# A change to a kernel

A Trainium2 kernel in raw Bass. Each change is traced through the code before it is run; then its result is given, and at the end why.

## The inputs

From the reference program:

~~~python
D_MODEL = 1024
BATCH = 1
SEQ = 256
DEPTH = 1
DEC_BATCH = 1
DEC_SEQ = 1024
PAST_LEN = 512
GRID_W = 64
HEAD_DIM = 128
N_HEADS = D_MODEL // HEAD_DIM
N_KV_HEADS = N_HEADS // 4
Q_BLOCK = 128
ROPE_THETA = 10000.0
ATTN_W = N_HEADS * HEAD_DIM
KV_W = N_KV_HEADS * HEAD_DIM
POOL_WINDOWS = (2, 4, 8, 16)
POOL_GROUPS = len(POOL_WINDOWS)
POOL_W = D_MODEL // 2
POOL_GC = POOL_W // POOL_GROUPS
IN_W = ATTN_W + 2 * KV_W + POOL_W + 2 * D_MODEL
N_EXP_GROUPS = 4
EXP_PER_GROUP = 4
N_EXPERTS = N_EXP_GROUPS * EXP_PER_GROUP
TOP_K = 2
D_EXPERT = 256
EPS = 1e-6
kernel_name = "hybrid_diffusion_prefix_gqa_pool_hiermoe_step"
_drawn_inputs = setup_inputs
def setup_inputs(seed: int = 0) -> dict:
    key = jax.random.key(seed)
    ks = jax.random.split(key, 26)
    f32 = jnp.float32
    nrm = lambda k, shape, s: jax.random.normal(k, shape, f32) * s
    return {
        'x_prompt': nrm(ks[0], (BATCH, SEQ, D_MODEL), 1.0),
        'x_sample': nrm(ks[1], (DEC_BATCH, DEC_SEQ, D_MODEL), 1.0),
        'cache_k': nrm(ks[2], (DEC_BATCH, DEPTH, PAST_LEN, N_KV_HEADS, HEAD_DIM), 1.0),
        'cache_v': nrm(ks[3], (DEC_BATCH, DEPTH, PAST_LEN, N_KV_HEADS, HEAD_DIM), 1.0),
        'c': nrm(ks[4], (DEC_BATCH, D_MODEL), 1.0),
        'c_ctx': nrm(ks[5], (D_MODEL,), 1.0),
        'norm1_g': 1.0 + nrm(ks[6], (DEPTH, D_MODEL), 0.02),
        'norm2_g': 1.0 + nrm(ks[7], (DEPTH, D_MODEL), 0.02),
        'w_ada': nrm(ks[8], (DEPTH, D_MODEL, 6 * D_MODEL), 0.5 * D_MODEL ** -0.5),
        'b_ada': nrm(ks[9], (DEPTH, 6 * D_MODEL), 0.02),
        'w_in': nrm(ks[10], (DEPTH, D_MODEL, IN_W), D_MODEL ** -0.5),
        'q_norm_g': 1.0 + nrm(ks[11], (DEPTH, HEAD_DIM), 0.02),
        'k_norm_g': 1.0 + nrm(ks[12], (DEPTH, HEAD_DIM), 0.02),
        'w_pool': nrm(ks[13], (DEPTH, POOL_GROUPS, POOL_GC, POOL_GC), POOL_GC ** -0.5),
        'pool_scale': 1.0 + nrm(ks[14], (DEPTH, POOL_W), 0.02),
        'w_branch_a': nrm(ks[15], (DEPTH, ATTN_W, D_MODEL), ATTN_W ** -0.5),
        'w_branch_b': nrm(ks[16], (DEPTH, POOL_W, D_MODEL), POOL_W ** -0.5),
        'w_out': nrm(ks[17], (DEPTH, D_MODEL, D_MODEL), D_MODEL ** -0.5),
        'w_router_group': nrm(ks[18], (DEPTH, D_MODEL, N_EXP_GROUPS), D_MODEL ** -0.5),
        'w_router_expert': nrm(ks[19], (DEPTH, D_MODEL, N_EXPERTS), D_MODEL ** -0.5),
        'w_exp_gate': nrm(ks[20], (DEPTH, N_EXPERTS, D_MODEL, D_EXPERT), D_MODEL ** -0.5),
        'w_exp_up': nrm(ks[21], (DEPTH, N_EXPERTS, D_MODEL, D_EXPERT), D_MODEL ** -0.5),
        'w_exp_down': nrm(ks[22], (DEPTH, N_EXPERTS, D_EXPERT, D_MODEL), D_EXPERT ** -0.5),
        'final_norm_g': 1.0 + nrm(ks[23], (D_MODEL,), 0.02),
    }
def setup_inputs(seed=0):
    import zlib
    import numpy as np
    out = dict(_drawn_inputs(seed))
    spreads = {}
    factors = {'cache_k': 8.0,
     'cache_v': 8.0,
     'norm1_g': 2.887,
     'norm2_g': 5.567,
     'q_norm_g': 8.0,
     'k_norm_g': 3.092,
     'pool_scale': 8.0,
     'final_norm_g': 2.902}
    for name, (base, spread) in spreads.items():
        noise = np.random.default_rng([zlib.crc32(name.encode()), seed]).standard_normal(out[name].shape)
        drawn = base * np.exp(spread * noise) if base else spread * noise
        out[name] = __import__('jax').numpy.asarray(drawn.astype(out[name].dtype))
    for name, factor in factors.items():
        out[name] = (out[name] * factor).astype(out[name].dtype)
    return out
~~~

## The kernel

This version passes the check below. Parts that the changes do not touch are left out, as marked.

~~~python
from collections import namedtuple
from contextlib import ExitStack
import numpy as np
import concourse.bass as bass
from concourse import mybir
ALU = mybir.AluOpType
ACT = mybir.ActivationFunctionType
AX = mybir.AxisListType
F32 = mybir.dt.float32
F32R = mybir.dt.float32r
I32 = mybir.dt.int32
P = 128
D = 1024
CTX, LAT, PAST = 256, 1024, 512
TOK = CTX + LAT
TILES = TOK // P
CTX_TILES = CTX // P
KC = D // P
HEADS, KV, HD = 8, 2, 128
# ... lines 20 to 23 left out
EG, EPG, NE, FE = 4, 4, 16, 256
# ... lines 25 to 28 left out
QUAD = 32
# ... lines 30 to 36 left out
HOME, T = 2, 108
FILLS = -(-TOK // T)
HOMES = HOME * NE
WHOLE = float(3 << 22)
SPARE = max(min(k * -(-(TOK - HOME * T) // T), (2 * TOK - (HOME * T - T + 1) * k) // T) for k in range(1, NE + 1))
SLOTS = HOMES + SPARE
# ... lines 43 to 46 left out
    def step(self, ins):
        ins.then_inc(self.sem, 1)
        self.n += 1
        self.eng.wait_ge(self.sem, self.extra + self.n)
# ... lines 51 to 55 left out
def build(nc, io, last_block=99):
    with ExitStack() as ctx:
        base = (nc.sbuf_base + 31) // 32 * 32
        def at(name, shape, dt, off):
            return nc.alloc_sbuf_tensor_at(name, shape, dt, offset=base + off)
# ... lines 61 to 65 left out
        KB = 1024
        RA, RHL, RKV, RW, RS, RC = 0, 40 * KB, 120 * KB, 176 * KB, 200 * KB, 205 * KB
        psum = ctx.enter_context(nc.psum_tensor("psum", [P, 4096], F32))
# ... lines 69 to 73 left out
        ident = small("ident", [P, P])
# ... lines 75 to 86 left out
        rstd = small("rstd", [P, TILES])
        rt = small("rt", [P, TILES])
# ... lines 89 to 127 left out
        sq = [at(f"sq{j}", [P, TOK], F32, RKV + (40 + 5 * j) * KB) for j in range(2)]
# ... lines 129 to 159 left out
        AUX = (3072, 3584)
# ... lines 161 to 173 left out
        with nc.Block() as block:
# ... lines 175 to 457 left out
            def _(act):
# ... lines 459 to 479 left out
                def split(n, j):
                    act.wait_ge(s["w_in0"], 16 * (n + 1))
                    act.wait_ge(s[f"mm{j}"], n)
                    nc.scalar.copy(w_hi[j][:], w_raw[:, :, j * P:(j + 1) * P]).then_inc(s[f"w_hi{j}"], 1)
# ... lines 484 to 528 left out
                def q_sums_out():
# ... lines 530 to 532 left out
                    turned = psum[:, AUX[1]:AUX[1] + 3 * P].rearrange("p (r c h) -> p c r h", c=4, h=QUAD)
                    nc.scalar.copy(q_ss[:, 0:6, :].rearrange("p (c r) h -> p c r h", r=3), turned[:, 0:2, :, 0:HEADS]).then_inc(s["qs_in"], 1)
                    nc.scalar.copy(q_ss[:, 6:10, :].rearrange("p (c r) h -> p c r h", r=2), turned[:, 2:4, 0:2, 0:HEADS]).then_inc(s["qs_in"], 1)
                def root(n, j):
                    act.wait_ge(s["ss_mm"], 2 * n + j + 1)
                    act.wait_ge(s["rs_mm"], j)
                    nc.scalar.activation(rt[:], psum[:, par_sets[j] + TOK:par_sets[j] + TOK + TILES], ACT.Sqrt,
                                         bias=eps[:], scale=1.0 / HD).then_inc(s["rt_sq"], 1)
# ... lines 541 to 570 left out
                def short_exp(z):
                    act.wait_ge(s["s_neg_max"], z + 1)
                    act.wait_ge(s["s_turned"], 2 * z)
                    for g in range(GRP):
                        nc.scalar.activation(sprob[:, g, :], psum[:, AUX[0] + CTX * g:AUX[0] + CTX * (g + 1)], ACT.Exp,
                                             bias=short_nmax[:, g:g + 1], scale=q_tab[:, z % 2, z // 2, 0, g:g + 1], accum_out=short_sum[:, g:g + 1]).then_inc(s["s_exped"], 1)
# ... lines 577 to 616 left out
            def _(pool):
                def split(n, j):
                    pool.wait_ge(s[f"w_hi{j}"], n + 1)
                    nc.gpsimd.tensor_tensor(w_lo[j][:], w_raw[:, :, j * P:(j + 1) * P], w_hi[j][:], ALU.subtract).then_inc(s[f"w_lo{j}"], 1)
# ... lines 621 to 662 left out
            def _(dve):
# ... lines 664 to 832 left out
                with dve.Fori(0, Q_PAIRS) as i:
                    own.enter(i, 12)
                    for j in range(2):
# ... lines 836 to 838 left out
                        dve.sem_inc(s["q_fin"], 1)
                    own.leave(Q_PAIRS)
                for j in range(2):
                    norm_rope(4, j, kraw[j][:], lambda a, b: kraw[j][a:b, CTX:TOK])
                    dve.sem_inc(s["k_fin"], 1)
# ... lines 844 to 853 left out
                def short_norm(z):
                    dve.wait_ge(s["s_exped"], GRP * (z + 1))
                    own.step(nc.vector.reciprocal(short_inv[:], short_sum[:]))
                    nc.vector.tensor_tensor(sprob[:], sprob[:], short_inv[:].unsqueeze(2).broadcast_to([P, GRP, CTX]), ALU.mult).then_inc(s["s_normed"], 1)
# ... lines 858 to 896 left out
        merged = at("merged", [P, KC, TOK], F32, RA)
# ... lines 898 to 903 left out
        x1 = at("x1", [P, TILES, D], F32, RHL)
# ... lines 905 to 911 stand in the diff
        w_scaled = at("w_scaled", [P, 2, KC, QUAD], F32, RS)
# ... lines 913 to 917 left out
        logits = at("logits", [P, TILES, NR], F32, RHL + 43 * KB)
        for n in ("b_hi b_lo a_hi a_lo wo_hi wo_lo at_hi at_lo pl_hi pl_lo rows_ps rows_r rows_st mmB mmA b_out a_out a_in0 a_in1 ga_in merged last "
                  "mh ml mmO o_gated o_x1 sq rt turned x1T parts parts_r logit cst_ps consts wr w_scaled casts h2 h2_st0 h2_st1").split():
            s["m_" + n] = sem("b3_" + n)
        b_in = [sem(f"b3_b_in{q}") for q in range(4)]
        landed = [sem(f"b3_landed{t}") for t in range(TILES)]
        GB_IN, WO_IN = 16, 32
        X_IN = [48] * KC + [16] * (TILES - KC)
        Y_IN = [n + 16 for n in X_IN]
# ... lines 927 to 931 left out
        def row_of(name, q):
            a = 2 * ROW_AT[name]
            return io["rows"][a:a + 2 * KC, :].rearrange("(c q) n -> q c n", q=2)[q:q + 1].broadcast_to([P, KC, P])
# ... lines 935 to 960 left out
        def over_units(eng, prologue, step, epilogue, own=None, per=0, merge_weights=lambda: None):
# ... lines 962 to 1027 left out
        id_sum = routed("id_sum", [P, HOMES])
        trash = routed("trash", [P, HOMES])
        assert r_at[0] <= RC
        k_at = [RHL + 56 * KB]
        def kept(name, shape, dt):
            k_at[0] += (4 * int(np.prod(shape[1:])) + 31) // 32 * 32
            return at(name, shape, dt, k_at[0] - (4 * int(np.prod(shape[1:])) + 31) // 32 * 32)
        ids = kept("ids", [P, SLOTS], I32)
# ... lines 1036 to 1042 stand in the diff
        n_tiles, ends = (kept(n, [P, NE], F32) for n in ("n_tiles", "ends"))
        assert k_at[0] <= RHL + 60 * KB
# ... lines 1045 to 1049 left out
        for n in "g_max e_sum e_dif e_w mask ranks onehot ids_ps weights_ps rows dve_c".split():
# ... lines 1051 to 1058 left out
        xT = [at(f"xT{q}", [P, KC, 4 * T], F32R, (RW + 8 * KB, RHL + 60 * KB)[q]) for q in range(2)]
        yst = [at(f"yst{j}", [P, D], F32, RHL + (40 + 4 * j) * KB) for j in range(2)]
        yst_last = at("yst_last", [P, D], F32, RA + 36 * KB)
        gu_x, gu_s = ([at(f"{n}{c}", [P, 2, 2 * T], F32, RHL + o * KB + 1728 * c) for c in range(2)] for n, o in (("gu_x", 74), ("gu_s", 48)))
        sig, hid = ([at(f"{n}{c}", [P, 2 * T], F32, RHL + o * KB + 896 * c) for c in range(2)] for n, o in (("sig", 52), ("hid", 54)))
        hid_hi = [at(f"hid_hi{q}", [P, 2, 2 * T], F32R, (RS + 2 * KB, RHL + 78 * KB)[q]) for q in range(2)]
        hid_lo = [at(f"hid_lo{q}", [P, 2, 2 * T], F32R, (RW + 22 * KB, RS)[q]) for q in range(2)]
        x_s = at("x_s", [P, KC, T], F32, RW + 8 * KB)
        sig_s, hid_s = (at(n, [P, 2, P], F32, RHL + o * KB) for n, o in (("sig_s", 48), ("hid_s", 49)))
        hidT_s = at("hidT_s", [P, 2, T], F32, RHL + 50 * KB)
        x_row = [kept(f"x_row{j}", [P, 1], I32) for j in range(2)]
        y_row = [kept(f"y_row{j}", [P, 1], I32) for j in range(2)]
        w_gu = io["w_gu"].rearrange("(e p) (c k n) -> e p c k n", p=P, k=KC, n=2 * P)
        w_dn = io["w_dn"].rearrange("(e p) (k n) -> e p k n", p=P, n=D)
        XT_PS, GU_PS, HT_PS, Y_PS = 2048, ((0, 512), (1024, 1536)), 1024, 3072
        def at_start(e, r):
            return isinstance(e, int) and e < 2 and r
        def turned_at(o):
# ... lines 1077 to 1087 stand in the diff
        def over_experts(eng, step, own=None, per=0):
            step(0, 0)
# ... lines 1090 to 1099 left out
        def last_rows(e, r):
            return not more(e, 1) and r == 1
        def later(e, n):
            return not isinstance(e, int) or e >= n
        def more(e, n):
            return not isinstance(e, int) or e + n < NE
# ... lines 1106 to 1109 left out
        def if_spare(eng, body):
            n = eng.value_load(n_spare[0:1, 0:1], min_val=0, max_val=SPARE)
# ... lines 1112 to 1124 stand in the diff
            def _(sp):
                sp.dma_start(io["gates"][2 * GATE_PAIRS], gst_late[0][:]).then_inc(s["c_st"], 16)
# ... lines 1127 to 1129 left out
                sp.wait_ge(s["a_scored"], 3 * GRP)
                for q in range(4):
# ... lines 1132 to 1140 stand in the diff
                for k in range(2, 4):
                    sp.dma_start(pool_raw[k][:], io["poolT"][k]).then_inc(loaded[k], 16)
                def load_gb(c):
                    sp.wait_ge(s["m_at_hi"], c + 1)
                    sp.wait_ge(s["m_at_lo"], c + 1)
                    sp.dma_start(merged[:, c, :], io["gates"][KC + c]).then_inc(landed[c], 16)
# ... lines 1147 to 1159 left out
                def load_wo(k):
                    sp.dma_start(wo_raw[k][:], io["w_out"][k]).then_inc(landed[k], 16)
                def load_x(t):
                    sp.dma_start(x1[:, t, :], io["x"][t]).then_inc(landed[t], 16)
                def load_row(name, dst, q):
                    sp.dma_start(dst[q][:], row_of(name, q)).then_inc(row_in[name, q], 16)
# ... lines 1166 to 1171 stand in the diff
                load_b(4)
# ... lines 1173 to 1213 left out
                for t in range(TILES):
# ... lines 1215 to 1219 left out
                                sp.dma_start(gu_raw[e][:, c], w_gu[e:e + 1, :, c].rearrange("o p k n -> p (o k) n")).then_inc(s[f"e_gu_in{e}{c}"], 16)
# ... lines 1221 to 1226 stand in the diff
                def load_dn(e, q):
                    sp.wait_ge(s["e_down"], 2 * e - 2)
                    sp.dma_start(dn_raw[q][:], w_dn[bass.ds(e, 1)].rearrange("o p k n -> p (o k) n")).then_inc(s[f"e_dn_in{q}"], 16)
                def step(e, q):
                    if more(e, 2):
                        load_gu(e + 2, q, 0)
                        load_gu(e + 2, q, 1)
                    if later(e, 1) and more(e, 1):
                        load_dn(e + 1, 1 - q)
                sp.wait_ge(s["r_rows"], 5)
                for q in range(2):
# ... lines 1238 to 1252 stand in the diff
                def split(x, w=None):
                    if not isinstance(x.u, int) or x.u > 1:
                        pool.wait_ge(s["a_scored"], 12 * x.u - 12)
                    if w:
                        pool.wait_ge(s["a_t_lo1"], uses(w, 1) + 1)
                    q = qT[:, x.kv * GRP:(x.kv + 1) * GRP, bass.ds(x.tok, P)]
                    pass_wait(pool)
                    nc.gpsimd.tensor_copy(q_hi[x.par][:], q).then_inc(s["a_q_hi_r"], 1)
                    pool.wait_ge(s["a_q_hi_r"], x.u)
                    if w:
                        pool.wait_ge(s["a_t_lo1"], uses(w, 2) + 1)
                    pass_wait(pool)
                    nc.gpsimd.tensor_copy(q_row[x.par][:], rows_of_q(x)).then_inc(s["a_q_row"], 1)
                    pass_wait(pool)
                    nc.gpsimd.tensor_tensor(q_lo[x.par][:], q, q_hi[x.par][:], ALU.subtract).then_inc(s["a_q_lo_r"], 1)
                def step(w, x, n, second=False):
                    if n is not None:
                        split(n, w)
# ... lines 1271 to 1275 left out
                for j in range(2):
                    pool.wait_ge(s["r_rows"], j + 1)
                    pass_wait(pool)
                    nc.gpsimd.indirect_dma_start(xg[j][0:T, :], None, io["h2d"], bass.IndirectOffsetOnAxis(x_row[j][0:T, :], 0)).then_inc(s[f"e_xg{j}"], 16)
# ... lines 1280 to 1287 left out
                def add_y(e, r):
                    if not last_rows(e, r):
                        pool.wait_ge(s["e_y"], 2 * e + r + 1)
                    rows, at_row = (yst_last, x_row[1]) if last_rows(e, r) else (yst[r], y_row[r])
                    own.step(nc.gpsimd.tensor_copy(at_row[0:T, :], out_ids[0:T, bass.ds(2 * e + r, 1)]))
                    if last_rows(e, r):
                        pool.wait_ge(s["e_y"], 2 * e + r + 1)
                    pass_wait(pool)
                    nc.gpsimd.indirect_dma_start(io["y_sum"], bass.IndirectOffsetOnAxis(at_row[0:T, :], 0), rows[0:T, :], None,
                                                 bounds_check=TOK - 1, oob_is_err=False, compute_op=ALU.add).then_inc(s["e_xg1" if last_rows(e, r) else f"e_y_st{r}"], 16)
                def step(e, q):
                    if more(e, 2):
                        load_x(e + 2, 0)
                        load_x(e + 2, 1)
                    if later(e, 1):
                        add_y(e - 1, 0)
                        add_y(e - 1, 1)
                pool.wait_ge(s["a_fill"], 16 * TILES)
                pool.wait_ge(s["r_rows"], 4)
# ... lines 1307 to 1316 left out
                def body():
                    pool.wait_ge(s["e_down"], 2 * NE)
                    nc.gpsimd.dma_start(route[:], io["route"]).then_inc(s["o_in"], 16)
                    pool.wait_ge(s["r_rows"], 6)
# ... lines 1321 to 1339 left out
                pool.sem_inc(s["f_all"], 1)
            @block.tensor
            def _(pe):
# ... lines 1343 to 1404 left out
                def step(w, x, n, second=False):
                    for g in range(GRP):
                        block_(w, g)
                        if g < GRP - 1:
                            head(x, g + 1)
                    if n is not None:
                        head(n, 0)
                    tail(w)
# ... lines 1413 to 1576 left out
                def gate_up(e, q, c):
# ... lines 1578 to 1584 left out
                    else:
                        pe.wait_ge(s["r_rows"], 5)
# ... lines 1587 to 1595 left out
                def down(e, q, r):
# ... lines 1597 to 1601 left out
                    if later(e, 1) and o:
                        pe.wait_ge(s["e_y"], 2 * e + r)
                    elif r and o:
                        pe.wait_ge(s["e_y"], 1)
# ... lines 1606 to 1610 left out
                    mm.then_inc(s["e_down"], 1)
                def step(e, q):
                    if later(e, 2) and more(e, 1):
                        turn(e + 1, 0)
                    gate_up(e, q, 0)
                    if not later(e, 2):
                        turn(e + 1, 0)
                    if later(e, 1):
                        down(e - 1, 1 - q, 0)
                    if more(e, 1):
                        turn(e + 1, 1)
                    gate_up(e, q, 1)
                    if later(e, 1):
                        down(e - 1, 1 - q, 1)
# ... lines 1625 to 1631 left out
                def body():
                    pe.wait_ge(s["r_onehot"], 5)
                    pe.wait_ge(s["e_y"], 2 * NE)
# ... lines 1635 to 1640 left out
                    with pe.Fori(0, SPARE) as i:
# ... lines 1642 to 1651 left out
                        for c in range(2):
                            mm = pe.transpose(psum[:, HT_PS + c * T:HT_PS + (c + 1) * T], hid_s[0:T, c, :], ident[0:T, 0:T])
                        mm.then_inc(s["o_hid_turned"], 1)
                        pe.wait_ge(s["o_hidT"], i + 1)
                        for h in range(2):
                            for c in range(2):
                                mm = pe.matmul(psum[0:T, Y_PS + 512 * h:Y_PS + 512 * (h + 1)], hidT_s[:, c, :], dn_raw[0][:, c, 512 * h:512 * (h + 1)],
# ... lines 1659 to 1685 stand in the diff
                    if g == 0 and (not isinstance(x.u, int) or x.u > 1):
# ... lines 1687 to 1690 left out
                    nc.scalar.activation(prob[x.par][:, g, 0:x.keys], psum[:, scores_at(x, g):scores_at(x, g) + x.keys], ACT.Exp, bias=nmax[:, x.par, g:g + 1],
                                         scale=q_row[x.par][:, 0, g:g + 1], accum_out=esum[:, x.par, g:g + 1]).then_inc(s["a_exped"], 1)
# ... lines 1693 to 1703 left out
                def step(w, x, n, second=False):
                    for g in range(GRP):
                        high(w, 3 * g + 1)
                        high(w, 3 * g + 2)
                        if g < GRP - 1:
                            high(w, 3 * g + 3)
                            head(x, g + 1)
                        if second:
                            v_high(1, g)
                    row(w)
                    if n is not None:
                        head(n, 0)
                    high(x, 0)
                def prologue():
                    act.sem_inc(s["a_row"], 1)
# ... lines 1719 to 1760 left out
                for c in range(KC):
                    act.wait_ge(landed[c], WO_IN)
# ... lines 1763 to 1775 left out
                for t in range(TILES):
# ... lines 1777 to 1780 left out
                    nc.scalar.activation(h2[t % 2][:], x1[:, t, :], ACT.Square, accum_out=ssq[:, t:t + 1]).then_inc(s["m_sq"], 1)
                    act.wait_ge(s["m_sq"], t + 1)
                    nc.scalar.activation(rstd[:, t:t + 1], ssq[:, t:t + 1], ACT.Sqrt, bias=eps[:], scale=1.0 / D).then_inc(s["m_rt"], 1)
# ... lines 1784 to 1800 left out
                def x_high(e, q, r):
                    act.wait_ge(s["e_turned"], 2 * e + r + 1)
                    if later(e, 2):
                        act.wait_ge(s["e_gu"], 2 * e - 2)
                    nc.scalar.copy(xT[q][:, :, r * T:(r + 1) * T].rearrange("p (b k) t -> p b k t", b=2),
                                   turned_at(Y_PS if at_start(e, r) else XT_PS)).then_inc(s["e_x_hi"], 1)
# ... lines 1807 to 1812 left out
                def from_low(e, c):
# ... lines 1814 to 1816 left out
                    nc.scalar.copy(gu_x[c][:], products(c)[:, :, 2 * T:4 * T]).then_inc(s["e_gu_x"], 1)
                def sigmoid(e, c):
                    act.wait_ge(s["e_gu_s"], 2 * e + c + 1)
                    if later(e, 1):
                        act.wait_ge(s["e_hid"], 2 * e + c - 1)
                    nc.scalar.activation(sig[c][:], gu_s[c][:, 0, :], ACT.Sigmoid).then_inc(s["e_sig"], 1)
                def hidden_high(e, q, c):
                    act.wait_ge(s["e_hid"], 2 * e + c + 1)
# ... lines 1825 to 1865 stand in the diff
                        nc.scalar.copy(x_s[:].rearrange("p (b k) t -> p b k t", b=2), x_turned).then_inc(s["o_xT"], 1)
                        act.wait_ge(s["o_gu"], i + 1)
                        nc.scalar.activation(sig_s[0:T], gate, ACT.Sigmoid).then_inc(s["o_sig"], 1)
# ... lines 1869 to 1884 stand in the diff
                        nc.scalar.activation(rstd[:, t - 1:t + 1], ssq[:, t - 1:t + 1], ACT.Sqrt, bias=eps[:], scale=1.0 / D).then_inc(s["f_rt"], 1)
            @block.vector
            def _(dve):
# ... lines 1888 to 1899 left out
                def low(x, c):
                    b, g = c % 3, c // 3
                    dve.wait_ge(s[f"a_t_hi{b}"], uses(x, g) + 1)
                    nc.vector.tensor_tensor(pT_lo[b][g % 2][:], psum[:, TP + 512 * b:TP + 512 * b + 512], pT_hi[b][g % 2][:],
                                            ALU.subtract).then_inc(s[f"a_t_lo{b}"], 1)
# ... lines 1905 to 1914 left out
                def v_low(kv, g):
                    v = split_rows(kv, g)
                    dve.wait_ge(s["a_v_hi"], GRP * kv + g + 1)
                    nc.vector.tensor_tensor(v_lo[v], vals[v], v_hi[v], ALU.subtract).then_inc(s["a_v_lo"], 1)
                def step(w, x, n, second=False):
                    for g in range(GRP):
                        low(w, 3 * g + 1)
                        if g < GRP - 1:
                            head(x, g + 1)
                        elif n is not None:
                            head(n, 0)
                        low(w, 3 * g + 2)
                        if g < GRP - 1:
                            low(w, 3 * g + 3)
                        if second:
                            v_low(1, g)
                    inverse_sums(x)
                    out(w)
                    low(x, 0)
# ... lines 1934 to 1942 left out
                def pool_low(k):
                    dve.wait_ge(s["m_pl_hi"], k + 1)
                    nc.vector.tensor_tensor(pool_lo[:, k, :], pool_raw[k][:], pool_hi[:, k, :], ALU.subtract).then_inc(s["m_pl_lo"], 1)
# ... lines 1946 to 1953 left out
                def merge_weights():
                    for q in range(2):
                        dve.wait_ge(s["m_b_hi"], q + 1)
                        nc.vector.tensor_tensor(wb_lo[q][:], wb_raw[q][:], wb_hi[q][:], ALU.subtract).then_inc(s["m_b_lo"], 1)
# ... lines 1958 to 1991 left out
                def gated(c, g, w):
# ... lines 1993 to 2050 left out
                def choose(a, b):
# ... lines 2052 to 2084 left out
                    dve.sem_inc(s["r_e_dif"], 1)
# ... lines 2086 to 2089 left out
                def home_rows(a, b):
# ... lines 2091 to 2102 left out
                    for c in range(2):
# ... lines 2104 to 2106 left out
                        if part or c:
                            dve.sem_inc(s["r_onehot"], 1)
# ... lines 2109 to 2137 left out
                for j in range(2):
                    ts(x_row[j][0:T, :], psum[0:T, IDS + j:IDS + j + 1], -1.0, 0.0, ALU.add, ALU.max).then_inc(s["r_rows"], 1)
                own.step(nc.vector.tensor_copy(id_sum[0:T, :], psum[0:T, IDS:IDS + HOMES]))
                dve.sem_inc(s["r_rows"], 1)
# ... lines 2142 to 2152 left out
                own.step(ts(ids[0:T, 0:HOMES], id_sum[0:T, :], -1.0, 0.0, ALU.add, ALU.max))
                own.step(nc.vector.tensor_copy(ranks[:, EARLY:TILES], rank))
                dve.wait_ge(s["r_ranks"], 3)
                count_ps = psum[:, COUNTS:COUNTS + TILES * NE].rearrange("p (t e) -> p e t", e=NE)
                own.step(nc.vector.reduce_sum(count[:], count_ps, AX.X))
# ... lines 2158 to 2163 stand in the diff
                    own.step(nc.vector.reduce_sum(n_tiles[:], fills[:], AX.X))
                    own.step(tt(sums[:], tabs["upto"].rearrange("p (e f) -> p e f", f=NE), n_tiles[:].unsqueeze(1).broadcast_to([P, NE, NE]), ALU.mult))
                    own.step(nc.vector.reduce_sum(ends[:], sums[:], AX.X))
                    own.step(nc.vector.tensor_copy(n_spare[:], ends[:, NE - 1:NE]))
# ... lines 2168 to 2173 stand in the diff
                    dve.wait_ge(s["e_x_hi"], 2 * e + r + 1)
                    hi, lo = (xT[q][:, :, (r + d) * T:(r + d + 1) * T].rearrange("p (b k) t -> p b k t", b=2) for d in (0, 2))
                    tt(lo, turned_at(Y_PS if at_start(e, r) else XT_PS), hi, ALU.subtract).then_inc(s["e_x_lo"], 1)
                def gu_low(e, q, c):
                    dve.wait_ge(s["e_gu_hi"], 2 * e + c + 1)
                    tt(gu_lo[q][:, c], gu_raw[q][:, c], gu_hi[q][:, c], ALU.subtract).then_inc(s["e_gu_lo"], 1)
                def dn_low(e, q):
                    dve.wait_ge(s["e_dn_hi"], e + 1)
                    tt(dn_lo[q][:], dn_raw[q][:], dn_hi[q][:], ALU.subtract).then_inc(s["e_dn_lo"], 1)
                def hidden(e, c):
# ... lines 2184 to 2186 left out
                    tt(gu_s[c][:], products(c)[:, :, 0:2 * T], gu_x[c][:], ALU.add).then_inc(s["e_gu_s"], 1)
                    dve.wait_ge(s["e_gu_s"], 2 * e + c + 1)
                    tt(gu_s[c][:, 1, :], gu_s[c][:, 1, :], gu_s[c][:, 0, :], ALU.mult).then_inc(s["e_prod"], 1)
                    dve.wait_ge(s["e_sig"], 2 * e + c + 1)
                    dve.wait_ge(s["e_prod"], 2 * e + c + 1)
                    if later(e, 1):
                        dve.wait_ge(s["e_hid_lo"], 2 * e + c - 1)
                    tt(hid[c][:], gu_s[c][:, 1, :], sig[c][:], ALU.mult).then_inc(s["e_hid"], 1)
# ... lines 2195 to 2200 stand in the diff
                    if more(e, 1):
                        gu_low(e + 1, 1 - q, 0)
                    if not later(e, 1):
                        x_low(1, 1, 0)
# ... lines 2205 to 2210 stand in the diff
                        gu_low(e + 1, 1 - q, 1)
                    else:
# ... lines 2213 to 2218 stand in the diff
                x_low(0, 0, 0)
                x_low(0, 0, 1)
# ... lines 2221 to 2226 stand in the diff
                    own.step(tt(starts[:], ends[:], n_tiles[:], ALU.subtract))
                    own.step(ts(starts[:], starts[:], float(HOMES - HOME), None, ALU.add))
# ... lines 2229 to 2253 left out
                    dve.sem_inc(s["r_onehot"], 1)
# ... lines 2255 to 2257 left out
                    own.step(ts(owner[:], owner[:], float(NE - 1), float(P), ALU.min, ALU.mult))
                    own.step(tt(owner[:], owner[:], tabs["row"].broadcast_to([P, SPARE]), ALU.add))
                    own.step(nc.vector.tensor_copy(wrow[:], owner[:]))
                    dve.wait_ge(s["r_ids_ps"], 2)
                    own.step(nc.vector.tensor_copy(id_sum[0:T, 0:SPARE], psum[0:T, IDS_S:IDS_S + SPARE]))
                    own.step(ts(ids[0:T, HOMES:SLOTS], id_sum[0:T, 0:SPARE], -1.0, 0.0, ALU.add, ALU.max))
                    own.step(nc.vector.scalar_tensor_tensor(trash[0:T, 0:SPARE], id_sum[0:T, 0:SPARE], 0.0, tabs["trash"][0:T, HOMES:SLOTS], ALU.is_equal, ALU.mult))
# ... lines 2265 to 2270 stand in the diff
                        dve.wait_ge(s["o_sig"], i + 1)
# ... lines 2272 to 2283 stand in the diff
                def finish(t):
                    r, a, b = rstd[:, t:t + 2], nsq[:, t:t + 2], ntmp[:, t:t + 2]
                    dve.wait_ge(s["f_sq"], t + 2)
                    own.step(ts(a, ssq[:, t:t + 2], 1.0 / D, EPS, ALU.mult, ALU.add))
                    dve.wait_ge(s["f_rt"], t // 2 + 1)
                    own.step(nc.vector.reciprocal(r, r))
                    own.step(nc.vector.scalar_tensor_tensor(b, r, -0.5, a, ALU.mult, ALU.mult))
# ... lines 2291 to 2310 stand in the diff
ROUTE_W = sum(w for _, w in ROUTE_TABLES)
# ... lines 2312 to 2377 left out
    io = {name: nc.dram_tensor("in_" + name, a.shape, f32, kind="ExternalInput").ap() for name, a in arrays.items()}
    for name, shape in (("y", (TOK, D)), ("out_k", (KV, HD, CTX)), ("out_v", (KV, HD, CTX))):
        io[name] = nc.dram_tensor(name, shape, f32, kind="ExternalOutput").ap()
    for name, shape in (("gates", (2 * KC, P, TOK)), ("poolT", (4, P, TOK)), ("rows", (14 * KC, P)), ("csd", (2, D)), ("h2d", (TOK, D)), ("y_sum", (TOK, D))):
        io[name] = nc.dram_tensor(name, shape, f32).ap()
# ... lines 2383 to 2386 left out
~~~

## The check

Each version is built for the chip and then run in the instruction-level simulator with its race detector on. The run must end, and the outputs must be finite and agree with the reference within bounds. A version can fail by a data race, a semaphore race, a deadlock, NaN or inf, wrong values, a read of memory that it has not written, or a refusal by the build. The simulator fills memory that was never written with NaN and refuses most reads of bytes that still belong to an earlier tile.

## Change 1, to the kernel above

~~~diff
--- before.py
+++ after.py
@@ -905,7 +905,9 @@
         gt1_row, m2_row, sh2_row = ([at(f"{n}{q}", [P, KC, P], F32, RHL + (o + 4 * q) * KB) for q in range(2)]
                                     for n, o in (("gt1_row", 40), ("m2_row", 48), ("sh2_row", 56)))
         h2 = [at(f"h2_{j}", [P, D], F32, RHL + (64 + 4 * j) * KB) for j in range(2)]
-        gt2_row = [at(f"gt2_row{q}", [P, KC, P], F32, RA + (16 + 4 * q) * KB) for q in range(2)]
+        gt2_row = [at(f"gt2_row{q}", [P, KC, P], F32, o) for q, o in enumerate((RA + 16 * KB, RHL + 8 * KB))]
+        gt2_lat = gt2_row[1][:].rearrange("p k n -> p (k n)")
+        gate_w = [at(f"gate_w{j}", [P, D], F32, RHL + (12 + 4 * j) * KB) for j in range(2)]
         x1T = at("x1T", [P, KC, P], F32, RHL + 72 * KB)
         route = at("route", [P, ROUTE_W], F32, RHL + 76 * KB)
         w_route = at("w_route", [P, KC, NR], F32, RHL + 79 * KB + 256)
@@ -1036,7 +1038,7 @@
         wrow = kept("wrow", [P, SPARE], I32)
         n_spare = kept("n_spare", [P, 1], I32)
         out_ids = kept("out_ids", [P, SLOTS], I32)
-        w_slot = kept("w_slot", [P, SLOTS], F32)
+        w_slot, w_lat, w_ctx = (kept(n, [P, SLOTS], F32) for n in ("w_slot", "w_lat", "w_ctx"))
         w_top = kept("w_top", [P, 2, TILES], F32)
         chosen = kept("chosen", [P, 2, TILES, NE], F32)
         ranks = kept("ranks", [P, TILES, NE], F32)
@@ -1077,11 +1079,11 @@
             return psum[:, o:o + 1024].rearrange("p (b n) -> p b n", n=512)[:, :, 0:4 * T].rearrange("p b (k t) -> p b k t", t=T)
         x_turned = turned_at(XT_PS)
         for n in ("pool_c xg0 xg1 turned x_hi x_lo gu_in00 gu_in01 gu_in10 gu_in11 dn_in0 dn_in1 gu_hi gu_lo dn_hi dn_lo "
-                  "gu gu_x gu_s prod sig hid hid_hi hid_lo down y y_st0 y_st1").split():
+                  "gu gu_x gu_s prod sig hid hid_hi hid_lo down gate_in gate_w y y_st0 y_st1").split():
             s["e_" + n] = sem("b5_" + n)
         for n in "rows final all".split():
             s["f_" + n] = sem("b6_" + n)
-        for n in "pool_c in turned xT gu sig hid_s hid hid_turned hidT down y y_st".split():
+        for n in "pool_c in turned xT gu sig hid_s hid hid_turned hidT gate_w down y y_st".split():
             s["o_" + n] = sem("b5b_" + n)
         def products(c):
             return psum[:, GU_PS[c][0]:GU_PS[c][0] + 1024].rearrange("p (h n) -> p h n", n=512)
@@ -1112,13 +1114,11 @@
             with eng.If(n > 0):
                 body()
         y = [at(f"y_{t}", [P, D], F32, RKV + 4 * t * KB) for t in range(TILES)]
-        BY_PE = (0, 1, 2, 3, 4, 6, 8)
-        BY_DVE = [t for t in range(TILES) if t not in BY_PE]
         def total(t):
-            return psum[:, 1024 * (BY_PE.index(t) % 4):1024 * (BY_PE.index(t) % 4) + D] if t in BY_PE else x1[:, t, :]
+            return x1[:, t, :] if t < CTX_TILES else y[t][:]
         final_g = at("final_g", [P, D], F32, RA + 24 * KB)
         junk = [at(f"junk{j}", [P, D], F32, RA + (28 + 4 * j) * KB) for j in range(2)]
-        for n in "clear gated sum summed sq rt normed st dve_c".split():
+        for n in "gated summed sq rt normed st dve_c".split():
             s["f_" + n] = sem("b6_" + n)
         with nc.Block() as block:
             @block.sync
@@ -1132,9 +1132,9 @@
                     sp.dma_start(wb_raw[q][:], io["w_merge_b"][q]).then_inc(b_in[q], 16)
                 sp.dma_start(pool_raw[1][:], io["poolT"][1]).then_inc(loaded[1], 16)
                 sp.wait_ge(s["a_zero"], 1)
-                for t in range(TILES):
+                for t in range(CTX_TILES):
                     sp.dma_start(io["y_sum"][t * P:(t + 1) * P, :], stage[:, 0:D]).then_inc(s["a_fill"], 16)
-                sp.wait_ge(s["a_fill"], 16 * TILES)
+                sp.wait_ge(s["a_fill"], 16 * CTX_TILES)
                 sp.dma_start(pool_raw[0][:], io["poolT"][0]).then_inc(loaded[0], 16)
                 for b in range(3):
                     sp.wait_ge(s[f"a_turned{b}"], GRP * 15)
@@ -1166,6 +1166,8 @@
                 def store_h2(t):
                     sp.wait_ge(s["m_h2"], t + 1)
                     sp.dma_start(io["h2d"][t * P:(t + 1) * P, :], h2[t % 2][:]).then_inc(s[f"m_h2_st{t % 2}"], 16)
+                    if t >= CTX_TILES:
+                        sp.dma_start(io["y_sum"][t * P:(t + 1) * P, :], x1[:, t, :]).then_inc(s["a_fill"], 16)
                 load_gb(0)
                 load_gb(1)
                 load_gb(2)
@@ -1221,6 +1223,8 @@
                     store_h2(t)
                 for j in range(2):
                     sp.wait_ge(s[f"m_h2_st{j}"], 8 * TILES)
+                sp.wait_ge(s["a_fill"], 16 * TILES)
+                sp.dma_start(gt2_row[1][:], row_of("gt2", 1)).then_inc(s["e_gate_in"], 16)
                 def load_gu(e, q, c):
                     sp.wait_ge(s["e_gu"], 2 * e + c - 3)
                     sp.dma_start(gu_raw[q][:, c], w_gu[bass.ds(e, 1), :, c].rearrange("o p k n -> p (o k) n")).then_inc(s[f"e_gu_in{q}{c}"], 16)
@@ -1238,15 +1242,14 @@
                     sp.dma_start(dn_raw[q][:], w_dn[q:q + 1].rearrange("o p k n -> p (o k) n")).then_inc(s[f"e_dn_in{q}"], 16)
                 over_experts(sp, step)
                 sp.wait_ge(s["e_gu"], 2 * NE)
-                for q in range(2):
-                    sp.dma_start(gt2_row[q][:], row_of("gt2", q)).then_inc(s["f_rows"], 16)
+                sp.dma_start(gt2_row[0][:], row_of("gt2", 0)).then_inc(s["f_rows"], 16)
                 sp.dma_start(final_g[:], io["final_g"].broadcast_to([P, D])).then_inc(s["f_final"], 16)
                 sp.wait_ge(s["f_all"], 1)
                 for t in range(TILES):
                     sp.dma_start(y[t][:], io["y_sum"][t * P:(t + 1) * P, :]).then_inc(landed[t], 16)
                 for t in range(TILES):
                     sp.wait_ge(s["f_normed"], t + 1)
-                    sp.dma_start(io["y"][t * P:(t + 1) * P, :], x1[:, t, :]).then_inc(s["f_st"], 16)
+                    sp.dma_start(io["y"][t * P:(t + 1) * P, :], total(t)).then_inc(s["f_st"], 16)
                 sp.wait_ge(s["f_st"], 16 * TILES)
             @block.gpsimd
             def _(pool):
@@ -1659,27 +1662,6 @@
                                                start=(c == 0), stop=(c == 1))
                         mm.then_inc(s["o_down"], 1)
                 if_spare(pe, body)
-                def residual(t):
-                    n = BY_PE.index(t)
-                    if n >= 4:
-                        pe.wait_ge(s["f_normed"], BY_PE[n - 4] + 1)
-                    for h in (0, 512):
-                        pe.matmul(total(t)[:, h:h + 512], ident[:], x1[:, t, h:h + 512], start=True, stop=False)
-                def join(t):
-                    pe.wait_ge(s["f_gated"], t + 1)
-                    for h in (0, 512):
-                        mm = pe.matmul(total(t)[:, h:h + 512], ident[:], y[t][:, h:h + 512], start=False, stop=True)
-                    mm.then_inc(s["f_sum"], 1)
-                pe.wait_ge(s["e_y"], 2 * NE)
-                pe.wait_ge(s["f_clear"], 1)
-                for n, t in enumerate(BY_PE[0:4]):
-                    if n == 2:
-                        pe.wait_ge(s["f_all"], 1)
-                    residual(t)
-                for n, t in enumerate(BY_PE):
-                    join(t)
-                    if 3 <= n < len(BY_PE) - 1:
-                        residual(BY_PE[n + 1])
             @block.scalar
             def _(act):
                 def head(x, g):
@@ -1825,41 +1807,45 @@
                     if later(e, 2):
                         act.wait_ge(s["e_down"], 2 * e - 2)
                     nc.scalar.copy(hid_hi[q][:, c, :], hid[c][:]).then_inc(s["e_hid_hi"], 1)
-                def y_out(e, r):
-                    act.wait_ge(s["e_down"], 2 * e + r + 1)
-                    if later(e, 1) and not last_rows(e, r):
-                        act.wait_ge(s[f"e_y_st{r}"], 16 * e)
-                    o = Y_PS if more(e, 1) else (Y_PS, 0)[r]
-                    nc.scalar.mul((yst_last if last_rows(e, r) else yst[r])[0:T, :], psum[0:T, o:o + D], w_slot[0:T, bass.ds(2 * e + r, 1)]).then_inc(s["e_y"], 1)
+                def gate_weights(e, r):
+                    if not later(e, 1) and r == 0:
+                        act.wait_ge(s["e_gate_in"], 16)
+                        act.wait_ge(s["r_rows"], 5)
+                    if later(e, 1):
+                        act.wait_ge(s["e_y"], 2 * e + r - 1)
+                    i = bass.ds(2 * e + r, 1)
+                    nc.scalar.activation(gate_w[r][0:T, :], gt2_lat[0:T, :], ACT.Identity, bias=w_ctx[0:T, i], scale=w_lat[0:T, i]).then_inc(s["e_gate_w"], 1)
                 def step(e, q):
                     if later(e, 1) and more(e, 1):
                         x_high(e + 1, 1 - q, 0)
                     if more(e, 1):
                         gu_high(e + 1, 1 - q, 0)
+                    if later(e, 1):
+                        gate_weights(e - 1, 0)
                     from_low(e, 0)
                     if not later(e, 1):
                         x_high(1, 1, 0)
                         x_high(1, 1, 1)
                     sigmoid(e, 0)
                     hidden_high(e, q, 0)
-                    if later(e, 1):
-                        y_out(e - 1, 0)
-                        if more(e, 1):
-                            x_high(e + 1, 1 - q, 1)
+                    if later(e, 1) and more(e, 1):
+                        x_high(e + 1, 1 - q, 1)
                     if more(e, 1):
                         gu_high(e + 1, 1 - q, 1)
                     dn_high(e, q)
+                    if later(e, 1):
+                        gate_weights(e - 1, 1)
                     from_low(e, 1)
                     sigmoid(e, 1)
                     hidden_high(e, q, 1)
-                    if later(e, 1):
-                        y_out(e - 1, 1)
                 x_high(0, 0, 0)
                 x_high(0, 0, 1)
                 over_experts(act, step)
-                y_out(NE - 1, 0)
-                y_out(NE - 1, 1)
+                gate_weights(NE - 1, 0)
+                gate_weights(NE - 1, 1)
                 def body():
+                    act.wait_ge(s["r_rows"], 6)
+                    act.wait_ge(s["e_y"], 2 * NE)
                     with act.Fori(0, SPARE) as i:
                         gate = psum[0:T, 0:2 * FE].rearrange("p (c h n) -> p c h n", c=2, h=2)[:, :, 0, :]
                         act.wait_ge(s["o_turned"], i + 1)
@@ -1869,16 +1855,16 @@
                         act.wait_ge(s["o_hid_turned"], i + 1)
                         nc.scalar.copy(hidT_s[:].rearrange("p c n -> p (c n)"), psum[:, HT_PS:HT_PS + 2 * T]).then_inc(s["o_hidT"], 1)
                         act.wait_ge(s["o_down"], i + 1)
-                        nc.scalar.mul(yst[0][0:T, :], psum[0:T, Y_PS:Y_PS + D], w_slot[0:T, bass.ds(i + HOMES, 1)]).then_inc(s["o_y"], 1)
-                    act.wait_ge(s["o_y"], SPARE)
+                        h = bass.ds(i + HOMES, 1)
+                        nc.scalar.activation(gate_w[0][0:T, :], gt2_lat[0:T, :], ACT.Identity, bias=w_ctx[0:T, h], scale=w_lat[0:T, h]).then_inc(s["o_gate_w"], 1)
+                        act.wait_ge(s["o_y"], i + 1)
                 if_spare(act, body)
-                act.sem_inc(s["f_clear"], 1)
                 nc.scalar.activation(rt[:, 0:1], eps[:], ACT.Sqrt)
                 for t in range(TILES):
-                    if t in BY_PE:
-                        act.wait_ge(s["f_sum"], BY_PE.index(t) + 1)
+                    if t < CTX_TILES:
+                        act.wait_ge(s["f_summed"], t + 1)
                     else:
-                        act.wait_ge(s["f_summed"], BY_DVE.index(t) + 1)
+                        act.wait_ge(landed[t], Y_IN[t])
                     nc.scalar.activation(junk[t % 2][:], total(t), ACT.Square, accum_out=ssq[:, t:t + 1]).then_inc(s["f_sq"], 1)
                     act.wait_ge(s["f_sq"], t + 1)
                     if t % 2:
@@ -2158,6 +2144,9 @@
                 dve.sem_inc(s["r_rows"], 1)
                 own.step(nc.vector.scalar_tensor_tensor(trash[0:T, :], id_sum[0:T, :], 0.0, tabs["trash"][0:T, 0:HOMES], ALU.is_equal, ALU.mult))
                 own.step(nc.vector.scalar_tensor_tensor(out_ids[0:T, 0:HOMES], id_sum[0:T, :], -1.0, trash[0:T, :], ALU.add, ALU.add))
+                def stream_weights(a, b):
+                    own.step(nc.vector.scalar_tensor_tensor(w_lat[0:T, a:b], id_sum[0:T, 0:b - a], float(CTX + 1), w_slot[0:T, a:b], ALU.is_ge, ALU.mult))
+                    own.step(tt(w_ctx[0:T, a:b], w_slot[0:T, a:b], w_lat[0:T, a:b], ALU.subtract))
                 def slot_table():
                     own.step(tt(fills[:], count[:].unsqueeze(2).broadcast_to([P, NE, FILLS]),
                                 tabs["tile0"].unsqueeze(1).broadcast_to([P, NE, FILLS]), ALU.is_gt))
@@ -2168,6 +2157,7 @@
                     dve.wait_ge(s["r_weights_ps"], 1)
                     own.step(nc.vector.tensor_copy(w_slot[0:T, 0:HOMES], psum[0:T, WEIGHTS:WEIGHTS + HOMES]))
                     own.step(tt(w_slot[0:T, 0:HOMES], w_slot[0:T, 0:HOMES], psum[0:T, WEIGHTS + HOMES:WEIGHTS + 2 * HOMES], ALU.add))
+                    stream_weights(0, HOMES)
                     dve.sem_inc(s["r_rows"], 1)
                 tt = nc.vector.tensor_tensor
                 def x_low(e, q, r):
@@ -2195,6 +2185,13 @@
                 def hidden_low(e, q, c):
                     dve.wait_ge(s["e_hid_hi"], 2 * e + c + 1)
                     tt(hid_lo[q][:, c, :], hid[c][:], hid_hi[q][:, c, :], ALU.subtract).then_inc(s["e_hid_lo"], 1)
+                def y_out(e, r):
+                    dve.wait_ge(s["e_gate_w"], 2 * e + r + 1)
+                    dve.wait_ge(s["e_down"], 2 * e + r + 1)
+                    if later(e, 1) and not last_rows(e, r):
+                        dve.wait_ge(s[f"e_y_st{r}"], 16 * e)
+                    o = Y_PS if more(e, 1) else (Y_PS, 0)[r]
+                    tt((yst_last if last_rows(e, r) else yst[r])[0:T, :], psum[0:T, o:o + D], gate_w[r][0:T, :], ALU.mult).then_inc(s["e_y"], 1)
                 def step(e, q):
                     if later(e, 1) and more(e, 1):
                         x_low(e + 1, 1 - q, 0)
@@ -2205,6 +2202,8 @@
                         x_low(1, 1, 1)
                     hidden(e, 0)
                     hidden_low(e, q, 0)
+                    if later(e, 1):
+                        y_out(e - 1, 0)
                     if later(e, 1) and more(e, 1):
                         x_low(e + 1, 1 - q, 1)
                     if more(e, 1):
@@ -2213,6 +2212,8 @@
                         dn_low(e, q)
                     hidden(e, 1)
                     hidden_low(e, q, 1)
+                    if later(e, 1):
+                        y_out(e - 1, 1)
                     if more(e, 1):
                         dn_low(e, q)
                 gu_low(0, 0, 0)
@@ -2221,6 +2222,8 @@
                 slot_table()
                 gu_low(0, 0, 1)
                 over_experts(dve, step)
+                y_out(NE - 1, 0)
+                y_out(NE - 1, 1)
                 def body():
                     dve.wait_ge(s["e_down"], 2 * NE)
                     dve.wait_ge(s["o_in"], 16)
@@ -2265,6 +2268,7 @@
                     own.step(nc.vector.scalar_tensor_tensor(out_ids[0:T, HOMES:SLOTS], id_sum[0:T, 0:SPARE], -1.0, trash[0:T, 0:SPARE], ALU.add, ALU.add))
                     own.step(nc.vector.tensor_copy(w_slot[0:T, HOMES:SLOTS], psum[0:T, WEIGHTS:WEIGHTS + SPARE]))
                     own.step(tt(w_slot[0:T, HOMES:SLOTS], w_slot[0:T, HOMES:SLOTS], psum[0:T, WEIGHTS + SPARE:WEIGHTS + 2 * SPARE], ALU.add))
+                    stream_weights(HOMES, SLOTS)
                     dve.sem_inc(s["r_rows"], 1)
                     with dve.Fori(0, SPARE) as i:
                         gate, up = (psum[0:T, 0:2 * FE].rearrange("p (c h n) -> p c h n", c=2, h=2)[:, :, h, :] for h in range(2))
@@ -2272,12 +2276,15 @@
                         nc.vector.tensor_tensor(sig_s[0:T], sig_s[0:T], gate, ALU.mult).then_inc(s["o_hid_s"], 1)
                         dve.wait_ge(s["o_hid_s"], i + 1)
                         nc.vector.tensor_tensor(hid_s[0:T], sig_s[0:T], up, ALU.mult).then_inc(s["o_hid"], 1)
+                        dve.wait_ge(s["o_down"], i + 1)
+                        dve.wait_ge(s["o_gate_w"], i + 1)
+                        nc.vector.tensor_tensor(yst[0][0:T, :], psum[0:T, Y_PS:Y_PS + D], gate_w[0][0:T, :], ALU.mult).then_inc(s["o_y"], 1)
                 if_spare(dve, body)
                 own = Tally(dve, s["f_dve_c"])
                 tt, ts = nc.vector.tensor_tensor, nc.vector.tensor_scalar
                 def gate(t):
                     dve.wait_ge(landed[t], Y_IN[t])
-                    tt(y[t][:], y[t][:], gt2_row[int(t >= CTX_TILES)][:].rearrange("p k n -> p (k n)"), ALU.mult).then_inc(s["f_gated"], 1)
+                    tt(y[t][:], y[t][:], gt2_row[0][:].rearrange("p k n -> p (k n)"), ALU.mult).then_inc(s["f_gated"], 1)
                 def join(t):
                     dve.wait_ge(s["f_gated"], t + 1)
                     tt(x1[:, t, :], x1[:, t, :], y[t][:], ALU.add).then_inc(s["f_summed"], 1)
@@ -2291,20 +2298,15 @@
                     own.step(tt(b, b, r, ALU.mult))
                     own.step(nc.vector.scalar_tensor_tensor(r, b, 1.5, r, ALU.add, ALU.mult))
                     for u in (t, t + 1):
-                        nc.vector.scalar_tensor_tensor(x1[:, u, :], total(u), rstd[:, u:u + 1], final_g[:], ALU.mult, ALU.mult).then_inc(s["f_normed"], 1)
-                dve.wait_ge(s["f_rows"], 32)
+                        nc.vector.scalar_tensor_tensor(total(u), total(u), rstd[:, u:u + 1], final_g[:], ALU.mult, ALU.mult).then_inc(s["f_normed"], 1)
+                dve.wait_ge(s["f_rows"], 16)
+                for t in range(CTX_TILES):
+                    gate(t)
+                for t in range(CTX_TILES):
+                    join(t)
+                dve.wait_ge(s["f_final"], 16)
                 for t in range(0, TILES, 2):
-                    gate(t)
-                    gate(t + 1)
-                    for u in (t, t + 1):
-                        if u in BY_DVE:
-                            join(u)
-                    if t == 4:
-                        dve.wait_ge(s["f_final"], 16)
-                    if t >= 4:
-                        finish(t - 4)
-                finish(TILES - 4)
-                finish(TILES - 2)
+                    finish(t)
         return {}
 ROUTE_TABLES = [("desc", EG), ("before", P), ("tile0", FILLS), ("upto", NE * NE), ("home", NE), ("slot", SLOTS), ("token", TILES),
                 ("col", P), ("row", 1), ("trash", SLOTS)]
~~~

### Trace

1. The hunks in order.
- Layout: `gt2_row[1]` moves to RHL+8 KB. `gate_w[0]` and `gate_w[1]` are new at RHL+12 and RHL+16 KB. `w_lat` and `w_ctx` join `kept`.
- Semaphores: e_gate_in, e_gate_w and o_gate_w are added; f_clear and f_sum go. `total(t)` becomes x1 for t<2 and y[t] otherwise.
- SP: zero fill covers tiles 0 and 1, x1 tiles 2..9 are stored into `y_sum`, `gt2_row[1]` loads early, and the output store reads `total(t)`.
- PE: the residual/join tail is removed.
- ACT: `y_out` is replaced by `gate_weights`; the spare loop and the final waits change.
- DVE: `stream_weights` and `y_out` are new, the spare loop gains a multiply, and the tail is rewritten.

2. Does `kept` still fit? TOK−216 = 1064 gives 10 tiles. For k=2, min(20, 2342//108=21)=20; for k=3, min(30, 20)=20; k=4 gives 19. SPARE is 20 and SLOTS is 52, so 208 bytes pad to 224. The sum is ids 224, wrow 96, n_spare 32, out_ids 224, three weight tables 672, w_top 96, chosen 1280, ranks 640, n_tiles and ends 128. That is 3392 bytes, under the assert's 4096; x_row and y_row add 128 for 3520, below xT[1] at RHL+60 KB.

3. Are the bytes for the gate buffers free? x1 tile t lies at RHL+4t KB, so gt2_row[1] takes tile 2 and gate_w takes tiles 3 and 4. Their new last reader is the store under `if t >= CTX_TILES`. a_fill gets 32 from the zero fill and 8×16 from x1, 160 in all, and `sp.wait_ge(s["a_fill"], 16 * TILES)` stands before the gt2 load. The full total means every store landed, so sharing one semaphore is harmless. The first gate_w write waits `e_gate_in` 16, which follows that wait. The DVE read of x1 for h2 is covered by m_h2. The PE turns for routing are in left-out lines; the norm chain reached m_h2 = 10 before the SP load. Tiles 0 and 1 stay whole for the tail.

4. Is the row in DRAM ready so much earlier? `row_of("gt2", 1)` reads `io["rows"]`. The wait on rows_st is left out. The other row loads from the same tensor precede this point on SP, but whether their wait covers gt2 is unseen. No printed line contradicts it.

5. Is y_sum complete before accumulation? Pool waits `a_fill` 160 before `add_y`. Rows 0..255 start at zero and rows 256..1279 at x1; no row is written twice by the fills.

6. Weights: id_sum is token+1, as `-1.0, ALU.add` on it gives ids. Token 256 gives 257 ≥ CTX+1, so w_lat = w for latent rows, and w_ctx = w − w_lat is exactly 0 there. ACT forms gt2·w_lat + w_ctx: gate·w for latent, w for context. The context tiles are multiplied by gt2_row[0] in the tail. Each gate is applied once.

7. Does id_sum survive until slot_table? It is now read after x_low(0,0,·). xT[0] spans RW+8 to RW+21.5 KB. id_sum is near the end of the routed area, which ends by RC; the start is left out. hid_hi[0] at RS+2 KB and hid_lo are written only after DVE's `hidden`, which follows slot_table in DVE order. In the body it is rewritten with SPARE columns before `stream_weights(HOMES, SLOTS)`, widths 20 and 20. Nothing printed overwrites it earlier. The own.step waits order each result before its next use.

8. r_rows: x_row gives 2, id_sum 3, out_ids 4, slot_table 5, body 6. gate_weights(0,0) waits 5 and the ACT body waits 6, both after the weight tables. e=0 reaches gate_weights as an int, since `over_experts` puts e=0 and 1 outside the loop. ACT therefore does not miss the gate waits.

9. gate_w reuse: the last reader of gate_w[r] is y_out(e−1,r), count 2e+r−1, exactly the wait in gate_weights. e=1,r=0 waits 1; e=7,r=1 waits 14; e=15,r=1 waits 30. y_out waits e_gate_w 2e+r+1, giving 3, 16 and 32. All e_y increments now come from DVE in order.

10. Can the moved y_out form a cycle? At step 1, PE does gate_up(1,0), turn(2,0), then down(0,0) from expert 0's data. ACT makes gate_w(0,0) before from_low(1,0). DVE then passes y_out(0,0) with e_down 1. Only afterwards does DVE do x_low(2,·,1), whose turn follows down(0,0) on PE. PE down(0,1) waits e_y 1, already given. At step 7, down(6,0) waits e_y 12 = y_out(5,1), done at the end of DVE step 6; down(6,1) waits 13 = y_out(6,0), before DVE's second half. ACT's gate_weights(6,0) wants e_y 11, from step 6. At the last step, dn_low(15) precedes y_out(14,1), and down(15,0) wants 30. y_st waits: y_out(7,0) wants 112, seven adds through expert 6, which pool issues in step 7 after e_y 13. No cycle closes.

11. PSUM: y_out reads Y_PS banks 6 and 7, rewritten only behind e_y; the last rows use banks 0 and 1. PE's spare body waits e_y 32, so that use is drained too. The multiply has one PSUM and one SBUF input, both from partition 0, which the Trainium skill's PSUM page permits VectorE ("at most one tensor input from PSUM"). The scalar operands of ACT are [T,1] fp32.

12. Spare loop: formerly ACT's own order kept Y_PS safe, since the next hidT copy came after its read. Now DVE reads Y_PS. Could PE overwrite it? PE needs o_hidT i+1 from ACT, and ACT ended the previous trip with `act.wait_ge(s["o_y"], i + 1)`. At i=0 and i=19 that gives 1 and 20. The same wait protects gate_w[0]; the first trip is held by e_y 32. yst[0] against the preceding add relies on pool's input chain in left-out lines, which reaches DVE through o_down.

13. Removed PE tail: its waits (e_y, f_clear, f_all, f_normed, f_gated) guarded only PE's PSUM use, and no printed reader of f_sum or f_clear remains.

14. Tail: landed reaches 64 for t<8 and 32 for 8 and 9, equal to Y_IN. f_rows receives one DMA, 16. gate(0), gate(1), join(0), join(1) give f_summed 2. ACT squares x1 for t=0,1 and y[t] after landed for the rest. finish(0) waits f_sq 2 and f_rt 1; finish(8) waits 10 and 5. DVE's first touch of y[2] follows f_sq 4, which follows ACT's landed wait, so the arrival is ordered transitively. The in-place write comes after the square, and SP stores under f_normed t+1.

15. Semaphore names rise by one net; the full total cannot be formed.

16. No fault was found. The riskiest new access is the gt2 load over x1 tile 2, closed against its stores by `sp.wait_ge(s["a_fill"], 16 * TILES)`; the unseen rows_st wait and routed offsets leave some risk. The forecast is a pass.

Verdict before the run: it passes the check (chance of passing: 82 in 100).

### Result

The version passed the check. It also gave the right result on a Trainium2 chip.

## Why change 1 passed

A near version read memory that it had not written, or went out of bounds:

~~~text
RuntimeError: Attempt to read data for sbuf tensor gt2_lat_3587 (id: 160) accessed memory that's potentially conflicting with
  - gt2_row1_3586 (line 60, 
~~~

From that version to this one:

~~~diff
--- before.py
+++ after.py
@@ -907,5 +907,5 @@
         h2 = [at(f"h2_{j}", [P, D], F32, RHL + (64 + 4 * j) * KB) for j in range(2)]
         gt2_row = [at(f"gt2_row{q}", [P, KC, P], F32, o) for q, o in enumerate((RA + 16 * KB, RHL + 8 * KB))]
-        gt2_lat = at("gt2_lat", [P, D], F32, RHL + 8 * KB)
+        gt2_lat = gt2_row[1][:].rearrange("p k n -> p (k n)")
         gate_w = [at(f"gate_w{j}", [P, D], F32, RHL + (12 + 4 * j) * KB) for j in range(2)]
         x1T = at("x1T", [P, KC, P], F32, RHL + 72 * KB)
~~~

The easiest place to break is the gate row that now sits on the bytes of x1 tile 2. The SP load fills it under the name `gt2_row[1]`. ACT reads it in `gate_weights` and in the spare loop as `gt2_lat`.

The line that keeps this right is `gt2_lat = gt2_row[1][:].rearrange("p k n -> p (k n)")`, a flat view of the tensor that the DMA writes. The near version instead made a separate tensor, `at("gt2_lat", [P, D], F32, RHL + 8 * KB)`, at the same offset. Its message says that a read of `gt2_lat` touched memory potentially conflicting with `gt2_row1`: the bytes belonged to the name that wrote them last. The deciding rule is thus the check's ownership rule, shown by the message. Both names cover the same 4 KB, so the near version would likely read the right values on a chip (not run).

Time order is held separately. `sp.wait_ge(s["a_fill"], 16 * TILES)` needs 2 + 8 stores at 16 each, 160, before the row overwrites x1. The DMA page of the Trainium skill says that only the full count means all data landed. ACT then waits `e_gate_in` at 16. The later tiles no longer need x1, since `y_sum` carries the residual.

The trace in hindsight. The forecast was right, resting on steps 3, 9, 10 and 12. Step 3 closed the timing of the reused bytes but never asked under which name `gt2_lat` reads them, which is the near version's fault; step 1 leaves that alias out as well.

Step 8 is false in "out_ids 4": the fourth `r_rows` increment stands before the trash and `out_ids` steps. `out_ids` is covered by the fifth, in `slot_table`, and reaches `add_y` through `e_y`. The forecast is unaffected.

Step 13 is too narrow in "guarded only PE's PSUM use": the `f_gated` wait in the removed `join` also held PE's read of `y[t]` in SBUF until DVE had gated it. That read went with the tail, so nothing was left unguarded.

Other counts recompute: 3392 and 3520 bytes, `a_fill` 160, `e_y` 30 and 32, landed 64 and 32.

Steps 4 (rows store), 7 (place of `id_sum`) and 12 (`yst[0]` against the add) rested on left-out lines. The pass settles steps 4 and 7 for the simulator, and step 12 only if the run entered the spare loop; the chip result was right too.

To carry over. When a change places a buffer over dead bytes and reads it in another shape, check both that the last readers' full DMA count is awaited and that the read is a view of the tensor that was written, not a second allocation at the same offset.
